# A change to a kernel

A Trainium2 kernel in raw Bass. Each change is traced through the code before it is run; then its result is given, and at the end why.

## The inputs

From the reference program:

~~~python
D_MODEL = 1024
BATCH = 1
SEQ = 256
DEPTH = 2
CONV_WIDTH = D_MODEL // 2
CONV_GROUPS = 8
CONV_K = 3
HEAD_DIM = 64
ATT_WIDTH = D_MODEL - CONV_WIDTH
ATT_HEADS = ATT_WIDTH // HEAD_DIM
IN_WIDTH = 3 * CONV_WIDTH + 3 * ATT_WIDTH
MOBA_BLOCK = 256
MOBA_TOPK = 3
QUERY_CHUNK = 32
ROPE_THETA = 10000.0
N_GROUPS = 4
EXPERTS_PER_GROUP = 4
N_EXPERTS = N_GROUPS * EXPERTS_PER_GROUP
TOP_K_IN_GROUP = 2
D_FF_EXPERT = D_MODEL // 4
EPS = 1e-6
NEG = -1e30
kernel_name = "hymba_conv_moba_hmoe_adaln"
_drawn_inputs = setup_inputs
def setup_inputs(seed: int = 0) -> dict:
    key = jax.random.key(seed)
    ks = jax.random.split(key, 24)
    f32 = jnp.float32
    D, L = D_MODEL, DEPTH
    def nrm(k, shape, s):
        return jax.random.normal(k, shape, f32) * s
    x = jax.random.normal(ks[0], (BATCH, SEQ, D), f32)
    c = jax.random.normal(ks[1], (BATCH, D), f32)
    offset = jax.random.randint(ks[2], (BATCH, 1), 0, 4096, dtype=jnp.int32)
    positions = offset + jnp.arange(SEQ, dtype=jnp.int32)[None, :]
    return {
        "x": x,
        "c": c,
        "positions": positions,
        "norm1_g": 1.0 + nrm(ks[3], (L, D), 0.02),
        "norm2_g": 1.0 + nrm(ks[4], (L, D), 0.02),
        "w_ada": nrm(ks[5], (L, D, 6 * D), 0.5 * D ** -0.5),
        "b_ada": nrm(ks[6], (L, 6 * D), 0.02),
        "w_in": nrm(ks[7], (L, D, IN_WIDTH), D ** -0.5),
        "conv_w": nrm(ks[8], (L, CONV_K, CONV_WIDTH), CONV_K ** -0.5),
        "q_norm_g": 1.0 + nrm(ks[9], (L, HEAD_DIM), 0.02),
        "k_norm_g": 1.0 + nrm(ks[10], (L, HEAD_DIM), 0.02),
        "conv_out_g": 1.0 + nrm(ks[11], (L, CONV_WIDTH), 0.02),
        "attn_out_g": 1.0 + nrm(ks[12], (L, ATT_WIDTH), 0.02),
        "w_out": nrm(ks[13], (L, D, D), D ** -0.5),
        "w_router_group": nrm(ks[14], (L, D, N_GROUPS), D ** -0.5),
        "b_router_group": nrm(ks[15], (L, N_GROUPS), 0.01),
        "w_router_expert": nrm(ks[16], (L, D, N_EXPERTS), D ** -0.5),
        "b_router_expert": nrm(ks[17], (L, N_EXPERTS), 0.01),
        "w_gate": nrm(ks[18], (L, N_EXPERTS, D, D_FF_EXPERT), D ** -0.5),
        "w_up": nrm(ks[19], (L, N_EXPERTS, D, D_FF_EXPERT), D ** -0.5),
        "w_down": nrm(ks[20], (L, N_EXPERTS, D_FF_EXPERT, D), D_FF_EXPERT ** -0.5),
    }
def setup_inputs(seed=0):
    import zlib
    import numpy as np
    out = dict(_drawn_inputs(seed))
    spreads = {}
    factors = {'norm1_g': 4.453,
     'norm2_g': 4.272,
     'q_norm_g': 8.0,
     'k_norm_g': 8.0,
     'conv_out_g': 6.026,
     'attn_out_g': 6.671,
     'b_router_group': 6.695,
     'b_router_expert': 8.0}
    for name, (base, spread) in spreads.items():
        noise = np.random.default_rng([zlib.crc32(name.encode()), seed]).standard_normal(out[name].shape)
        drawn = base * np.exp(spread * noise) if base else spread * noise
        out[name] = __import__('jax').numpy.asarray(drawn.astype(out[name].dtype))
    for name, factor in factors.items():
        out[name] = (out[name] * factor).astype(out[name].dtype)
    return out
~~~

## The kernel

This version passes the check below. Parts that the changes do not touch are left out, as marked.

~~~python
from contextlib import ExitStack
import concourse.bass as bass
import numpy as np
from concourse import mybir
ALU = mybir.AluOpType
ACT = mybir.ActivationFunctionType
AX = mybir.AxisListType
F32 = mybir.dt.float32
F32R = mybir.dt.float32r
I32 = mybir.dt.int32
P = 128
EPS = 1e-6
NEG = -1e30
# ... lines 14 to 20 left out
RING = 4
# ... lines 22 to 24 left out
def trunk(nc, x, c, positions, norm1_g, norm2_g, w_ada, b_ada, w_in, conv_w, q_norm_g, k_norm_g,
          conv_out_g, attn_out_g, w_out, w_rg, b_rg, w_re, b_re, w_gate, w_up, w_down, out):
    _, S, D = x.shape
    L = norm1_g.shape[0]
# ... lines 29 to 32 left out
    NE, _, F = w_gate.shape[1:]
    NG = w_rg.shape[2]
    EG = NE // NG
    NR = NG + NE
    T = S // P
    KD = D // P
# ... lines 39 to 42 left out
    UL = 16 + 3 * NE
# ... lines 44 to 53 left out
    with ExitStack() as ctx:
        def sb(name, shape, dt=F32):
            return ctx.enter_context(nc.sbuf_tensor(name, shape, dt))
        def sem(name):
            return ctx.enter_context(nc.semaphore(name))
        ps = ctx.enter_context(nc.psum_tensor("ps", [P, 8, 512], F32))
# ... lines 60 to 62 left out
        mod_rows = sb("mod_rows", [P, D])
        gates = sb("gates", [P, 2, D])
        res = sb("res", [P, T, D])
        act_hi = sb("act_hi", [P, KD, S], F32R)
        act_lo = sb("act_lo", [P, KD, S], F32R)
        tokmaj = sb("tokmaj", [P, T, D])
# ... lines 69 to 78 left out
        ones = sb("ones", [P, P])
# ... lines 80 to 98 left out
        mod_t = sb("mod_t", [P, 2, 2, KD])
        mod_b = sb("mod_b", [P, L, 6, KD])
        stat = sb("stat", [P, 64])
        rt = sb("rt", [P, 10, T, NR])
        rank = sb("rank", [P, NE])
        combine = sb("combine", [P, T, NE])
# ... lines 105 to 113 left out
        before = sb("before", [P, P])
        slots = sb("slots", [P, P])
        slot_of = sb("slot_of", [P, T, NG])
        cw = sb("cw", [P, NE])
        over = sb("over", [P, NG])
        over_any = sb("over_any", [P, 2])
        over_i = sb("over_i", [P, L, 2], I32)
# ... lines 121 to 130 left out
        unit_used = sem("unit_used")
        const_ready = sem("const_ready")
        rowsel_ready = sem("rowsel_ready")
        crep_ready = sem("crep_ready")
        ada_used = sem("ada_used")
        acc_done = sem("acc_done")
# ... lines 137 to 142 stand in the diff
        rstd_root = sem("rstd_root")
        xn_ready = sem("xn_ready")
        xT_done = sem("xT_done")
        hf_ready = sem("hf_ready")
        act_ready = sem("act_ready")
# ... lines 148 to 169 left out
        row_done = sem("row_done")
# ... lines 171 to 176 left out
        rexp_in = sem("rexp_in")
# ... lines 178 to 188 left out
        hg_ready = sem("hg_ready")
# ... lines 190 to 215 left out
        dve_step = sem("dve_step")
# ... lines 217 to 228 left out
        place_of = {v: q for q, v in enumerate(vectors)}
# ... lines 230 to 258 left out
        def _(sp):
# ... lines 260 to 278 left out
            def quarter(j):
                (l, which), b, u = vectors[j // 4], j // 2 % 2, j % 2
                c0 = which * D + b * 512
                return [(raw[:, slot_of_unit[("a", j)], :].rearrange("p (k n) -> p k n", k=4),
                         ada_v[l, :, 4 * u:4 * u + 4, c0:c0 + 512])]
            def extra_loads(l):
                sp.wait_ge(over_known, l + 1)
                with sp.If(sp.value_load(over_i[0:1, l, 0:1], min_val=0, max_val=1) > 0):
                    first = sp.value_load(over_i[0:1, l, 1:2], min_val=0, max_val=NG - 1) * EG
                    sp.wait_ge(unit_used, l * UL + 16)
# ... lines 289 to 317 left out
            sp.wait_ge(res_ready, L)
            sp.dma_start(out_v, res[:, :, :]).then_inc(out_done, 16)
            sp.wait_ge(out_done, 16)
        @block.gpsimd
        def _(pool):
# ... lines 323 to 339 left out
            for a in (0, 256):
                last = pool.affine_select(out=mask[:, a:a + P], in_=mask[:, a:a + P], compare_op=ALU.is_ge,
                                          fill=NEG, base=0, pattern=[[-1, P]], channel_multiplier=1)
            last.then_inc(const_ready, 1)
        @block.scalar
        def _(act):
            steps = [0]
            def link(ins):
                steps[0] += 1
                ins.then_inc(act_step, 1)
                act.wait_ge(act_step, steps[0])
# ... lines 351 to 353 left out
            act.dma_start(res[:, :, :], x_v).then_inc(x_in_sb, 16)
# ... lines 355 to 372 left out
            def split(n):
                r = slot_of_unit[("w", n)]
                act.wait_ge(raw_full[r], landed[("w", n)])
                if n >= RING:
                    act.wait_ge(unit_used, n - RING + 1)
                act.activation(whi[:, n % RING, :], raw[:, r, :], ACT.Copy).then_inc(hi_done, 1)
            def ahead(n):
                if n < NU:
                    split(n)
            def ada_out(v, b):
                q = place_of[v]
                act.wait_ge(acc_done, 2 * q + b + 1)
                if b == 0 and q > 0:
                    act.wait_ge(mod_used, q)
                act.activation(mod_rows[:, b * 512:(b + 1) * 512], ps[:, 6, :], ACT.Copy
                               ).then_inc(mod_evac, 1)
            def gate_biases(l):
                if l > 0:
                    act.wait_ge(res_ready, l)
                for h in range(2):
                    c0 = (3 * h + 2) * D
                    act.dma_start(gates[:, h, :], b_ada[l, c0:c0 + D].partition_broadcast(P)
                                  ).then_inc(gate_bias, 16)
            def norm_root(m):
                for t in range(T):
                    act.wait_ge(rstd_sum, T * m + t + 1)
                    act.activation(stat[:, 2 + t:3 + t], stat[:, t:t + 1], ACT.Sqrt, scale=1.0 / D,
                                   bias=eps_col).then_inc(rstd_root, 1)
            def norm_evac(m):
                act.wait_ge(mod_ready, m + 1)
                for bank in range(4):
                    act.wait_ge(xT_done, 4 * m + bank + 1)
                    for j in (2 * bank, 2 * bank + 1):
                        ins = act.activation(hf[:, j, :], ps[:, bank, (j % 2) * S:(j % 2 + 1) * S],
                                             ACT.Identity, scale=mod_t[:, m % 2, 1, j:j + 1],
                                             bias=mod_t[:, m % 2, 0, j:j + 1])
                    ins.then_inc(hf_ready, 1)
            act.wait_ge(c_in, 16)
            eps_col = stat[:, 63:64]
            act.wait_ge(crep_ready, 1)
            link(act.activation(stat[:, 40:40 + KD], c_col[:, :], ACT.Silu))
# ... lines 414 to 427 stand in the diff
                m = 2 * l
                if l > 0:
                    norm_root(m)
                    norm_evac(m)
                gate_biases(l)
                split(n0 + 4)
                split(n0 + 5)
                for w in range(2):
                    act.wait_ge(unit_used, n0 + 2 * w + 2)
                    bank = (4, 0)[w]
                    for t in range(T):
                        ins = act.activation(tokmaj[:, t, w * AW:(w + 1) * AW], ps[:, bank + t, :],
                                             ACT.Copy)
                    ins.then_inc(proj_evac, 1)
                    ada_out((l, 2), w)
                    if w == 0:
                        split(n0 + 6)
                        split(n0 + 7)
                split(n0 + 8)
                split(n0 + 9)
                act.wait_ge(unit_used, n0 + 6)
                act.activation(v_sb[:, :, :], ps[:, 2:4, :], ACT.Copy).then_inc(proj_evac, 1)
                act.wait_ge(qk_sum, l + 1)
                act.activation(stat[:, 4:36], stat[:, 4:36], ACT.Sqrt, scale=1.0 / HD,
                               bias=eps_col).then_inc(qk_root, 1)
                act.wait_ge(unit_used, n0 + 8)
                act.activation(cb[:, :, :], ps[:, 4:6, :].rearrange("p a (b s) -> p (a b) s", s=S),
                               ACT.Copy).then_inc(proj_evac, 1)
                split(n0 + 10)
                split(n0 + 11)
                ada_out((l, 3), 0)
                act.wait_ge(unit_used, n0 + 10)
# ... lines 460 to 462 left out
                for w in range(2):
                    act.wait_ge(qkT_done, 2 * l + w + 1)
                    bank = (4, 0)[w]
# ... lines 466 to 469 left out
                def exps(u):
                    act.wait_ge(max_ready, 4 * l + u + 1)
                    for h in (2 * u, 2 * u + 1):
                        for t in range(T):
                            cols = slice(0, P) if t == 0 else slice(P, 384)
                            ins = act.activation(work[:, h // 4, h % 4, cols], work[:, h // 4, h % 4, cols],
                                                 ACT.Exp, bias=stat[:, 4 + 8 * t + h:5 + 8 * t + h],
                                                 accum_out=stat[:, 20 + 8 * t + h:21 + 8 * t + h])
# ... lines 478 to 522 left out
                def group_in(g):
                    if g > 0:
                        act.wait_ge(group_ready, 2 * (NG * l + g))
                    for k in range(KD):
# ... lines 527 to 531 left out
                        if k % 4 == 3:
                            ins.then_inc(hg_ready, 1)
                group_in(0)
                split(n0 + 18)
                act.wait_ge(rexp_in, 2 * l + 1)
                act.activation(rt[:, 8, :, 0:NG], rt[:, 8, :, 0:NG], ACT.Exp).then_inc(rexp_out, 1)
                act.wait_ge(rexp_in, 2 * l + 2)
                act.activation(stat[:, 36:38], stat[:, 36:38], ACT.Exp).then_inc(rexp_out, 1)
# ... lines 540 to 544 left out
                for e in range(NE):
                    E = l * NE + e
                    act.wait_ge(unit_used, n0 + 16 + gu_unit(e, 1) + 1)
# ... lines 548 to 554 left out
                    if e >= 2:
                        act.wait_ge(unit_used, n0 + 16 + down_unit(e - 2) + 1)
# ... lines 557 to 581 left out
        def _(dve):
            steps = [0]
            def link(ins):
                steps[0] += 1
                ins.then_inc(dve_step, 1)
                dve.wait_ge(dve_step, steps[0])
# ... lines 588 to 592 left out
            def split(n):
                dve.wait_ge(hi_done, n + 1)
                dve.tensor_tensor(wlo[:, n % RING, :], raw[:, slot_of_unit[("w", n)], :],
                                  whi[:, n % RING, :].bitcast(F32), ALU.subtract).then_inc(lo_done, 1)
            def ahead(n):
                if n < NU:
                    split(n)
            def token_stat(m, t):
                dve.tensor_tensor_reduce(out=tokmaj[:, t, :], in0=res[:, t, :], in1=res[:, t, :],
                                         scale=1.0, scalar=0.0, op0=ALU.mult, op1=ALU.add,
                                         accum_out=stat[:, t:t + 1]).then_inc(rstd_sum, 1)
# ... lines 604 to 609 left out
            dve.memset(stat[:, 63:64], EPS).then_inc(crep_ready, 1)
            link(dve.memset(rowsel[:, :], 0.0))
            for q in range(4):
                last = dve.memset(rowsel[32 * q:32 * q + 1, :], 1.0)
            last.then_inc(rowsel_ready, 1)
            dve.wait_ge(x_in_sb, 16)
            for t in range(T):
                token_stat(0, t)
# ... lines 618 to 622 left out
            for t in range(T):
                last = dve.tensor_scalar(ang[:, 0, t, :], invf[:, :], pos_f[:, t:t + 1], None, ALU.mult)
            link(last)
            link(dve.tensor_scalar(ang[:, 1, :, :], ang[:, 0, :, :], 1.0 / (2 * np.pi), TOP_MAGIC,
                                   ALU.mult, ALU.add))
            link(dve.tensor_scalar(ang[:, 2, :, :], ang[:, 1, :, :], -TOP_MAGIC, None, ALU.add))
            for part in (TWO_PI_A, TWO_PI_B, TWO_PI_C):
                link(dve.scalar_tensor_tensor(out=ang[:, 0, :, :], in0=ang[:, 2, :, :], scalar=-float(part),
                                              in1=ang[:, 0, :, :], op0=ALU.mult, op1=ALU.add))
            link(dve.tensor_scalar(ang[:, 1, :, :], ang[:, 0, :, :], float(np.pi / 2), None, ALU.add))
            link(dve.tensor_scalar(ang[:, 2, :, :], ang[:, 1, :, :], float(np.pi), None, ALU.is_gt))
            link(dve.scalar_tensor_tensor(out=ang[:, 1, :, :], in0=ang[:, 2, :, :], scalar=-float(2 * np.pi),
                                          in1=ang[:, 1, :, :], op0=ALU.mult, op1=ALU.add))
# ... lines 636 to 638 left out
            link(dve.tensor_copy(r_hi[:, :, :, :], r_w[:, :, :, :]))
            link(dve.tensor_tensor(r_lo[:, :, :, :], r_w[:, :, :, :], r_hi[:, :, :, :].bitcast(F32),
                                   ALU.subtract))
            dve.wait_ge(crep_ready, 4)
            def modulation(a):
# ... lines 644 to 658 stand in the diff
                g2 = gates[:, h, :].rearrange("p (a b) -> p a b", a=2)
                dve.tensor_tensor(g2, g2, ps[:, 6:8, :], ALU.add).then_inc(gate_ready, 1)
            def activation_parts(m, banks):
                for bank in banks:
                    dve.wait_ge(hf_ready, 4 * m + bank + 1)
                    js = slice(2 * bank, 2 * bank + 2)
# ... lines 665 to 680 stand in the diff
                if l > 0:
                    for t in range(T):
# ... lines 683 to 690 stand in the diff
                        split(n)
                for w in range(2):
                    for s in range(2):
                        for half in range(2):
                            hs = slice(half * HH, half * HH + HH)
                            ins = dve.tensor_tensor(
                                trig[:, s, :, w, hs], sincos[:, 1 - s, :, :],
                                g_qk[:, l, w, hs].unsqueeze(1).to_broadcast([P, T, HH]), ALU.mult)
                link(ins)
                split(n0 + 4)
                split(n0 + 5)
                split(n0 + 6)
                split(n0 + 7)
                dve.wait_ge(proj_evac, 5 * l + 2)
                for t in range(T):
                    link(dve.tensor_tensor(wflat[:, t * 1024:(t + 1) * 1024], tokmaj[:, t, :],
                                           tokmaj[:, t, :], ALU.mult))
                dve.tensor_reduce(stat[:, 4:36], wflat[:, 0:2048].rearrange("p (h d) -> p h d", d=HD),
                                  AX.X, ALU.add).then_inc(qk_sum, 1)
                split(n0 + 8)
                split(n0 + 9)
                gate_add(l, 0)
                dve.wait_ge(qk_root, l + 1)
                link(dve.reciprocal(stat[:, 4:36], stat[:, 4:36]))
                for t in range(T):
                    qk = tokmaj[:, t, :].rearrange("p (h d) -> p h d", d=HD)
                    link(dve.tensor_tensor(qk, qk, stat[:, 4 + 16 * t:20 + 16 * t].unsqueeze(2)
                                           .to_broadcast([P, 2 * H, HD]), ALU.mult))
                    parts = [wflat[:, s * 1024:(s + 1) * 1024] for s in range(2)]
                    for s in range(2):
                        for w in range(2):
                            ins = dve.tensor_tensor(
                                parts[s][:, w * AW:(w + 1) * AW].rearrange("p (h d) -> p h d", d=HD),
                                tokmaj[:, t, w * AW:(w + 1) * AW].rearrange("p (h d) -> p h d", d=HD),
# ... lines 725 to 735 left out
                dve.wait_ge(unit_used, n0 + 12)
# ... lines 737 to 741 left out
                def softmax_max(u):
# ... lines 743 to 748 left out
                    for t in range(T):
                        cols = slice(0, P) if t == 0 else slice(P, 384)
# ... lines 751 to 776 left out
                dve.tensor_tensor(cc[:, :, :], cc[:, :, :], cb[:, :, :], ALU.mult).then_inc(yconv_ready, 1)
                heads_out(0)
                heads_out(1)
                split(n0 + 14)
                split(n0 + 15)
# ... lines 782 to 785 left out
                for j in range(KC):
                    ins = dve.scalar_tensor_tensor(out=cc[:, j, :], in0=cc[:, j, :],
                                                   scalar=g_conv[:, l, j:j + 1], in1=cb[:, 1, :],
                                                   op0=ALU.mult, op1=ALU.mult)
                link(ins)
                link(dve.tensor_copy(act_hi[:, 0:KC, :], cc[:, :, :]))
                dve.tensor_tensor(act_lo[:, 0:KC, :], cc[:, :, :], act_hi[:, 0:KC, :].bitcast(F32),
                                  ALU.subtract).then_inc(ymc_ready, 1)
                modulation(2 * l + 1)
                heads_out(3)
                dve.wait_ge(yatt_raw, 4 * (l + 1))
                for t in range(T):
                    ins = dve.tensor_tensor_reduce(out=tokmaj[:, t, AW:2 * AW], in0=tokmaj[:, t, 0:AW],
                                                   in1=tokmaj[:, t, 0:AW], scale=1.0, scalar=0.0,
                                                   op0=ALU.mult, op1=ALU.add, accum_out=stat[:, t:t + 1])
                ins.then_inc(yatt_sum, 1)
                dve.wait_ge(yatt_root, l + 1)
                link(dve.reciprocal(stat[:, 0:2], stat[:, 2:4]))
                for t in range(T):
                    ins = dve.tensor_scalar(tokmaj[:, t, 0:AW], tokmaj[:, t, 0:AW], stat[:, t:t + 1], None,
                                            ALU.mult)
                ins.then_inc(yatt_ready, 1)
                gate_add(l, 1)
                dve.wait_ge(yf_ready, l + 1)
# ... lines 810 to 818 stand in the diff
                dve.tensor_copy(logitT, ps[0:NR, 0, 0:S]).then_inc(logitT_ready, 1)
                dve.wait_ge(logit_done, l + 1)
                lg = rt[:, 0, :, :]
                link(dve.tensor_tensor(lg, ps[:, 0, S:S + T * NR].rearrange("p (t n) -> p t n", t=T),
                                       r_b[:, l, :].unsqueeze(1).to_broadcast([P, T, NR]), ALU.add))
                def col(i):
                    return stat[:, i:i + T]
                def wide(ap, n):
                    return ap.unsqueeze(2).to_broadcast([P, T, n])
                def first_max(values, n, top, onehot):
                    link(dve.tensor_reduce(top, values, AX.X, ALU.max))
                    link(dve.tensor_tensor(onehot, values, wide(top, n), ALU.is_equal))
                    link(dve.tensor_tensor(onehot, onehot, rank[:, NE - n:NE].unsqueeze(1)
                                           .to_broadcast([P, T, n]), ALU.mult))
                    link(dve.tensor_reduce(col(50), onehot, AX.X, ALU.max))
                    link(dve.tensor_tensor(onehot, onehot, wide(col(50), n), ALU.is_equal))
                glog = lg[:, :, 0:NG]
                goh_c = rt[:, 6, :, 0:NG]
                goh, oh1, oh2, em = (rt[:, i, :, 0:n] for i, n in ((1, NG), (2, NE), (3, NE), (4, NE)))
                first_max(glog, NG, col(52), goh)
                dve.tensor_copy(goh_c, goh).then_inc(oh_ready, 1)
                dve.tensor_tensor(rt[:, 8, :, 0:NG], glog, wide(col(52), NG), ALU.subtract
                                  ).then_inc(rexp_in, 1)
                link(dve.tensor_scalar(slot_of[:, :, :], goh, -BIG, BIG, ALU.mult, ALU.add))
                dve.wait_ge(place_done, l + 1)
                link(dve.tensor_tensor(slot_of[:, :, :], slot_of[:, :, :],
                                       ps[:, 3, 0:T * NG].rearrange("p (t g) -> p t g", t=T), ALU.add))
                for g in range(NG):
                    for t in range(T):
# ... lines 848 to 855 stand in the diff
                dve.tensor_reduce(over_any[:, 0:1], over[:, :], AX.X, ALU.max)
                link(dve.tensor_tensor(rt[:, 7, 0, 0:NG], over[:, :], slots[:, 0:NG], ALU.mult))
                link(dve.tensor_reduce(over_any[:, 1:2], rt[:, 7, 0, 0:NG], AX.X, ALU.add))
                dve.tensor_copy(over_i[:, l, :], over_any[:, :]).then_inc(over_known, 1)
                link(dve.tensor_scalar(rt[:, 5, :, 0:NG], goh, -1.0, -NEG, ALU.add, ALU.mult))
                for t in range(T):
                    e4 = [rt[:, i, t, 0:NE].rearrange("p (g e) -> p g e", e=EG) for i in (4,)][0]
                    link(dve.tensor_tensor(e4, rt[:, 0, t, NG:NR].rearrange("p (g e) -> p g e", e=EG),
                                           rt[:, 1, t, 0:NG].unsqueeze(2).to_broadcast([P, NG, EG]),
                                           ALU.mult))
# ... lines 866 to 875 stand in the diff
                    cols = slice((g % 2) * P, (g % 2 + 1) * P)
                    for half in range(2):
                        dve.wait_ge(hg_ready, 2 * (NG * l + g) + half + 1)
                        ks = slice(4 * half, 4 * half + 4)
                        link(dve.tensor_copy(act_hi[:, ks, cols], hg[:, ks, :]))
                        dve.tensor_tensor(act_lo[:, ks, cols], hg[:, ks, :], act_hi[:, ks, cols].bitcast(F32),
                                          ALU.subtract).then_inc(group_ready, 1)
                def group_out(g):
                    dve.wait_ge(unit_used, n0 + 16 + down_unit(EG * g + EG - 1) + 1)
                    if g > 0:
                        dve.wait_ge(scatter_done, T * (NG * l + g))
                    dve.tensor_tensor(y_sb.rearrange("p (a b) -> p a b", a=2), ps[:, 4:6, :],
                                      gates[:, 1, :].rearrange("p (a b) -> p a b", a=2), ALU.mult
                                      ).then_inc(y_ready, 1)
                def spread_in(g, t):
                    dve.wait_ge(scatter_done, T * (NG * l + g) + t + 1)
                    row = res[:, t, :].rearrange("p (a b) -> p a b", a=2)
                    bank = spread_bank(g, t)
# ... lines 894 to 899 stand in the diff
                dve.wait_ge(rexp_out, 2 * l + 2)
                link(dve.tensor_scalar(col(60), stat[:, 36:38], 1.0, None, ALU.add))
                link(dve.tensor_tensor(col(60), col(60), col(58), ALU.mult))
                link(dve.reciprocal(col(60), col(60)))
                link(dve.tensor_tensor(stat[:, 38:40], stat[:, 36:38], col(60), ALU.mult))
                link(dve.tensor_tensor(oh1, oh1, wide(col(60), NE), ALU.mult))
                link(dve.tensor_tensor(oh2, oh2, wide(stat[:, 38:40], NE), ALU.mult))
# ... lines 907 to 912 stand in the diff
                for e in range(NE):
                    E = l * NE + e
                    g = e // EG
                    dve.wait_ge(sil_done, E + 1)
                    if e >= 2:
                        dve.wait_ge(hidT_done, E - 1)
                    dve.scalar_tensor_tensor(out=hid[:, e % 2, :], in0=ps[:, e % 2, F:2 * F],
                                             scalar=cw[:, e:e + 1], in1=sil[:, e % 2, :],
                                             op0=ALU.mult, op1=ALU.mult).then_inc(hid_ready, 1)
                    if e % EG == 0 and g > 0:
# ... lines 923 to 938 stand in the diff
                with dve.If(dve.value_load(over_i[0:1, l, 0:1], min_val=0, max_val=1) > 0):
                    dve.wait_ge(scatter_used, T * NG * (l + 1))
                    dve.wait_ge(selT_ready, l + 1)
                    for t in range(T):
                        x_link(dve.tensor_tensor(rt[:, 7, t, 0:NG], slot_of[:, t, :], over[:, :], ALU.mult))
                    x_link(dve.tensor_scalar(rt[:, 9, 0, 0:NG], over[:, :], -BIG, BIG, ALU.mult, ALU.add))
                    for t in range(T):
                        x_link(dve.tensor_tensor(rt[:, 7, t, 0:NG], rt[:, 7, t, 0:NG], rt[:, 9, 0, 0:NG], ALU.add))
                    x_link(dve.tensor_reduce(over_any[:, 0:T], rt[:, 7, :, 0:NG], AX.X, ALU.min))
                    for t in range(T):
                        x_link(dve.tensor_scalar(sel[:, 0, t, :], slots[:, :], over_any[:, t:t + 1], -float(P),
                                               ALU.subtract, ALU.is_equal))
                        x_link(dve.tensor_tensor(rt[:, 9, t, 0:NE].rearrange("p (e g) -> p e g", g=NG),
                                               combine[:, t, :].rearrange("p (g e) -> p e g", g=NG),
                                               over[:, :].unsqueeze(1).to_broadcast([P, EG, NG]), ALU.mult))
                        ins = dve.tensor_reduce(rt[:, 7, t, 0:EG],
                                                rt[:, 9, t, 0:NE].rearrange("p (e g) -> p e g", g=NG),
                                                AX.X, ALU.add)
# ... lines 957 to 960 left out
                    for i in range(EG):
                        dve.wait_ge(x_sil, EG * l + i + 1)
                        dve.scalar_tensor_tensor(out=hid[:, 0, :], in0=ps[:, 0, F:2 * F], scalar=cw[:, i:i + 1],
                                                 in1=sil[:, 0, :], op0=ALU.mult, op1=ALU.mult
                                                 ).then_inc(x_hid, 1)
                    dve.wait_ge(x_used, 3 * EG * (l + 1))
                    dve.tensor_tensor(y_sb.rearrange("p (a b) -> p a b", a=2), ps[:, 4:6, :],
                                      gates[:, 1, :].rearrange("p (a b) -> p a b", a=2), ALU.mult
                                      ).then_inc(x_y, 1)
                    for t in range(T):
                        dve.wait_ge(x_back, T * l + t + 1)
                        row = res[:, t, :].rearrange("p (a b) -> p a b", a=2)
                        dve.tensor_tensor(row, row, ps[:, 6:8, :], ALU.add).then_inc(x_added, 1)
# ... lines 974 to 982 left out
        def _(pe):
            def wait_unit(n):
                pe.wait_ge(lo_done, n + 1)
                r = n % RING
                return whi[:, r, :], wlo[:, r, :]
            def ada_acc(v, b):
                q = place_of[v]
                if q > 0 or b > 0:
                    pe.wait_ge(mod_evac, 2 * q + b)
# ... lines 992 to 1001 left out
                        ins.then_inc(ada_used, 1)
                ins.then_inc(acc_done, 1)
            def ada_sum(v):
                q = place_of[v]
# ... lines 1006 to 1013 stand in the diff
                    for n in range(2):
                        ins = pe.matmul(ps[:, 6 + n, :], rowsel[:, :], mod_rows[:, n * 512:(n + 1) * 512],
                                        start=True, stop=True)
                ins.then_inc(mod_used, 1)
            def transposes(m):
                for t in range(T):
                    pe.wait_ge(xn_ready, T * m + t + 1)
                    for bank in range(4):
                        for j in (2 * bank, 2 * bank + 1):
                            ins = pe.transpose(ps[:, bank, (j % 2) * S + t * P:(j % 2) * S + (t + 1) * P],
                                               tokmaj[:, t, j::KD], ident[:, :])
# ... lines 1025 to 1032 left out
            ada_sum((0, 0))
# ... lines 1034 to 1036 left out
            ada_sum((0, 1))
            for l in range(L):
                n0 = l * UL
                if l > 0:
                    transposes(2 * l)
                for i in range(3):
                    bank = (4, 0, 2)[i]
                    for half in range(2):
# ... lines 1045 to 1053 left out
                        ins.then_inc(unit_used, 1)
# ... lines 1055 to 1057 left out
                def conv_block(i, bank):
                    for half in range(2):
# ... lines 1060 to 1068 left out
                        ins.then_inc(unit_used, 1)
                def qk_transposes(w):
                    bank = (4, 0)[w]
# ... lines 1072 to 1094 left out
                def scores(u):
                    for h, bank, _ in heads(u):
                        rows = slice((h % 2) * HD, (h % 2) * HD + HD)
                        for t in range(T):
                            cols = slice(0, P) if t == 0 else slice(P, 384)
# ... lines 1100 to 1109 left out
                def values(u):
                    pe.wait_ge(pT_ready, 4 * l + u + 1)
                    for h, bank, p in heads(u):
                        vs = slice(h * HD, (h + 1) * HD)
                        y0, y1 = slice(384, 384 + HD), slice(384 + HD, 384 + 2 * HD)
                        pe.matmul(ps[:, bank, y0], p[:, 0:P], v_sb[:, 0, vs], start=True, stop=True)
                        pe.matmul(ps[:, bank, y1], p[:, P:2 * P], v_sb[:, 0, vs], start=True, stop=False)
                        ins = pe.matmul(ps[:, bank, y1], p[:, 2 * P:3 * P], v_sb[:, 1, vs], start=False,
# ... lines 1118 to 1133 left out
                ada_sum((l, 4))
# ... lines 1135 to 1137 left out
                pe.wait_ge(yatt_raw, 4 * l + 2)
                for j in range(KC):
                    ins = pe.matmul(ps[:, 4, 0:S], ones[:, :], cb[:, j, :], start=(j == 0), stop=(j == KC - 1))
                ins.then_inc(csum_done, 1)
                probs_T(3)
# ... lines 1143 to 1160 stand in the diff
                pe.wait_ge(yatt_raw, 4 * (l + 1))
                for t in range(T):
                    out_proj(0, t)
                pe.wait_ge(yatt_ready, l + 1)
                for j in range(KC):
                    for t in range(T):
                        a0 = (j % 2) * S + t * P
                        ins = pe.transpose(ps[:, 4 + j // 2, a0:a0 + P], tokmaj[:, t, j:AW:KC], ident[:, :])
                ins.then_inc(yT_done, 1)
                if l + 1 < L:
                    ada_acc((l + 1, 0), 0)
# ... lines 1172 to 1180 stand in the diff
                transposes(2 * l + 1)
                if l + 1 < L:
                    ada_acc((l + 1, 1), 1)
                rw = (r_hi, r_lo)
                pe.wait_ge(xT_done, 4 * (2 * l + 2))
                pe.wait_ge(hf_ready, 4 * (2 * l + 1) + 1)
# ... lines 1187 to 1196 left out
                                       ident[0:NR, 0:NR])
                ins.then_inc(logit_done, 1)
                pe.wait_ge(oh_ready, l + 1)
                goh = rt[:, 6, :, 0:NG]
                pe.matmul(ps[:, 3, 0:T * NG], before[:, :], goh, start=True, stop=False, skip_group_check=True)
                pe.matmul(ps[:, 3, NG:2 * NG], ones[:, :], goh[:, 0, :], start=False, stop=True,
                          skip_group_check=True).then_inc(place_done, 1)
                for t in range(T):
# ... lines 1205 to 1215 stand in the diff
                    for k in range(KD):
                        for t in range(T):
                            ins = pe.matmul(ps[:, 6 + k // 4, (k % 4) * P:(k % 4 + 1) * P],
                                            tokmaj[:, t, k::KD], sel[:, g, t, :],
                                            start=(t == 0), stop=(t == T - 1))
                        if k % 4 == 3:
                            ins.then_inc(gather_done, 1)
                def scatter(g, t):
                    pe.wait_ge(y_ready, NG * l + g + 1)
                    if g < NG - 1:
                        pe.wait_ge(hg_ready, 2 * (NG * l + g + 1))
                    bank = spread_bank(g, t)
                    if t > 0 and bank == 6:
                        pe.wait_ge(scatter_used, T * (NG * l + g) + t)
                    for n in range(2):
                        ins = pe.matmul(ps[:, bank + n, :], selT[:, g, t, :], y_sb[:, n * 512:(n + 1) * 512],
                                        start=True, stop=True)
                    ins.then_inc(scatter_done, 1)
                def gate_up(e, half):
                    E = l * NE + e
# ... lines 1236 to 1242 left out
                    cols = slice((g % 2) * P, (g % 2 + 1) * P)
                    for kk in range(4):
                        k = 4 * half + kk
                        for p, (pa, pw) in enumerate(PASSES):
                            ins = pe.matmul(
                                ps[:, e % 2, :], acts[pa][:, k, cols],
# ... lines 1249 to 1251 left out
                def hid_transpose(e):
                    E = l * NE + e
# ... lines 1254 to 1259 left out
                def down(e):
                    E = l * NE + e
# ... lines 1262 to 1269 left out
                    for kk in range(2):
                        for p, (pa, pw) in enumerate(PASSES):
                            for n in range(2):
                                c0 = kk * D + n * 512
                                ins = pe.matmul(ps[:, 4 + n, :], hT[pa][:, e % 2, kk, :],
                                                w[pw][:, c0:c0 + 512], start=(i == 0 and kk == 0 and p == 0),
                                                stop=(i == EG - 1 and kk == 1 and p == 2))
                    ins.then_inc(unit_used, 1)
                pe.wait_ge(sel_ready, NG * l + 1)
                gather(0)
                pe.wait_ge(sel_ready, NG * (l + 1))
                for g in range(NG):
                    for t in range(T):
                        i = T * g + t
# ... lines 1284 to 1289 stand in the diff
                for g in range(NG):
                    for t in range(T):
                        ins = pe.matmul(ps[:, 3, 16 + EG * g:16 + EG * (g + 1)], sel[:, g, t, :],
                                        combine[:, t, EG * g:EG * (g + 1)], start=(t == 0), stop=(t == T - 1))
                ins.then_inc(cw_done, 1)
                for e in range(NE):
                    g, i = e // EG, e % EG
                    if e + 1 < NE:
                        gate_up(e + 1, 0).then_inc(unit_used, 1)
                    hid_transpose(e)
                    if e + 1 < NE:
                        gate_up(e + 1, 1).then_inc(unit_used, 1)
# ... lines 1302 to 1309 left out
                with pe.If(pe.value_load(over_i[0:1, l, 0:1], min_val=0, max_val=1) > 0):
                    pe.wait_ge(x_sel, l + 1)
                    pe.wait_ge(scatter_used, T * NG * (l + 1))
                    for k in range(KD):
                        for t in range(T):
                            pe.matmul(ps[:, 6 + k // 4, (k % 4) * P:(k % 4 + 1) * P], tokmaj[:, t, k::KD],
# ... lines 1316 to 1324 left out
                    for i in range(EG):
# ... lines 1326 to 1342 left out
                        for kk in range(2):
                            for n in range(2):
                                c0 = kk * D + n * 512
# ... lines 1346 to 1364 left out
def kernel(**inputs):
# ... lines 1366 to 1369 left out
    for name in _INS:
        a = np.ascontiguousarray(inputs[name])
        arrays[f"in_{name}_dram"] = a
        args.append(nc.dram_tensor(f"in_{name}_dram", a.shape, mybir.dt.from_np(a.dtype),
                                   kind="ExternalInput").ap())
# ... lines 1375 to 1379 left out
~~~

## The check

Each version is built for the chip and then run in the instruction-level simulator with its race detector on. The run must end, and the outputs must be finite and agree with the reference within bounds. A version can fail by a data race, a semaphore race, a deadlock, NaN or inf, wrong values, a read of memory that it has not written, or a refusal by the build. The simulator fills memory that was never written with NaN and refuses most reads of bytes that still belong to an earlier tile.

## Change 1, to the kernel above

~~~diff
--- before.py
+++ after.py
@@ -137,6 +137,7 @@
         mod_evac = sem("mod_evac")
         mod_used = sem("mod_used")
         mod_ready = sem("mod_ready")
+        shift_ready = sem("shift_ready")
         gate_done = sem("gate_done")
         gate_ready = sem("gate_ready")
         rstd_sum = sem("rstd_sum")
@@ -414,14 +415,15 @@
             act.activation(c_rep[:, :, :], stat[:, 40:40 + KD].unsqueeze(2).to_broadcast([P, KD, 32]),
                            ACT.Copy).then_inc(crep_ready, 1)
             norm_root(0)
-            ada_out((0, 0), 0)
+            for b in range(2):
+                ada_out((0, 0), b)
             act.wait_ge(crep_ready, 3)
             act.activation(sincos[:, :, :, :], ang[:, 0:2, :, :], ACT.Sin).then_inc(crep_ready, 1)
-            ada_out((0, 0), 1)
             for b in range(2):
                 ada_out((0, 1), b)
+            split(0)
             norm_evac(0)
-            for n in range(RING):
+            for n in range(1, RING):
                 split(n)
             for l in range(L):
                 n0 = l * UL
@@ -644,15 +646,22 @@
                 l, h = a // 2, a % 2
                 dve.wait_ge(mod_used, place_of[(l, 3 * h + 1)] + 1)
                 if a >= 2:
-                    if h == 0:
-                        dve.wait_ge(hf_ready, 4 * (a - 1))
-                    else:
-                        dve.wait_ge(hg_ready, 2 * NG * l)
+                    dve.wait_ge(hg_ready, 2 * NG * l)
                 link(dve.tensor_tensor(mod_t[:, h, :, :], ps[:, 7, 0:2 * KD].rearrange("p (v k) -> p v k", v=2),
                                        mod_b[:, l, 3 * h:3 * h + 2, :], ALU.add))
+                scaled(l, h)
+            def scaled(l, h):
                 dve.scalar_tensor_tensor(out=mod_t[:, h, 1, :], in0=mod_t[:, h, 1, :], scalar=1.0,
                                          in1=g_norm[:, h, l, :], op0=ALU.add, op1=ALU.mult
                                          ).then_inc(mod_ready, 1)
+            def next_shift(l):
+                dve.wait_ge(mod_used, place_of[(l + 1, 0)] + 1)
+                dve.tensor_tensor(mod_t[:, 0, 0, :], ps[:, 7, 0:KD], mod_b[:, l + 1, 0, :], ALU.add
+                                  ).then_inc(shift_ready, 1)
+            def next_scale(l):
+                dve.wait_ge(mod_used, place_of[(l + 1, 1)] + 1)
+                link(dve.tensor_tensor(mod_t[:, 0, 1, :], ps[:, 1, 0:KD], mod_b[:, l + 1, 1, :], ALU.add))
+                scaled(l + 1, 0)
             def gate_add(l, h):
                 dve.wait_ge(mod_used, place_of[(l, 3 * h + 2)] + 1)
                 dve.wait_ge(gate_bias, 32 * (l + 1))
@@ -665,16 +674,16 @@
                     link(dve.tensor_copy(act_hi[:, js, :], hf[:, js, :]))
                     dve.tensor_tensor(act_lo[:, js, :], hf[:, js, :], act_hi[:, js, :].bitcast(F32),
                                       ALU.subtract).then_inc(act_ready, 1)
-            def residual(l, t):
-                if t == 0:
-                    dve.wait_ge(row_done, l + 1)
-                else:
-                    dve.wait_ge(unit_used, l * UL + 16)
-                link(dve.tensor_tensor(tokmaj[:, t, :].rearrange("p (a b) -> p a b", a=2),
-                                       ps[:, 2 * t:2 * t + 2, :],
-                                       gates[:, 0, :].rearrange("p (a b) -> p a b", a=2), ALU.mult))
-                link(dve.tensor_tensor(res[:, t, :], res[:, t, :], tokmaj[:, t, :], ALU.add))
-                token_stat(2 * l + 1, t)
+            def residual(l, t, n):
+                cols = slice(n * 512, (n + 1) * 512)
+                link(dve.tensor_tensor(tokmaj[:, t, cols], ps[:, 2 * t + n, :], gates[:, 0, cols], ALU.mult))
+                link(dve.tensor_tensor(res[:, t, cols], res[:, t, cols], tokmaj[:, t, cols], ALU.add))
+            def half_stat(t, n, out):
+                cols = slice(n * 512, (n + 1) * 512)
+                return dve.tensor_tensor_reduce(out=tokmaj[:, t, cols], in0=res[:, t, cols], in1=res[:, t, cols],
+                                                scale=1.0, scalar=0.0, op0=ALU.mult, op1=ALU.add,
+                                                accum_out=out)
+            split(0)
             modulation(0)
             for l in range(L):
                 n0 = l * UL
@@ -683,8 +692,6 @@
                         token_stat(2 * l, t)
                     token_scale(2 * l)
                 activation_parts(2 * l, range(0, 2))
-                if l == 0:
-                    split(0)
                 activation_parts(2 * l, range(2, 4))
                 if l == 0:
                     for n in range(1, RING):
@@ -810,9 +817,20 @@
                 link(dve.tensor_copy(act_hi[:, KC:KD, :], hf[:, KC:KD, :]))
                 dve.tensor_tensor(act_lo[:, KC:KD, :], hf[:, KC:KD, :], act_hi[:, KC:KD, :].bitcast(F32),
                                   ALU.subtract).then_inc(yma_ready, 1)
+                if l + 1 < L:
+                    next_shift(l)
                 dve.wait_ge(gate_ready, 2 * l + 1)
-                for t in range(T):
-                    residual(l, t)
+                dve.wait_ge(row_done, 2 * l + 1)
+                for n in range(2):
+                    residual(l, 0, n)
+                token_stat(2 * l + 1, 0)
+                dve.wait_ge(row_done, 2 * l + 2)
+                residual(l, 1, 0)
+                half_stat(1, 0, stat[:, 1:2])
+                dve.wait_ge(unit_used, l * UL + 16)
+                residual(l, 1, 1)
+                link(half_stat(1, 1, stat[:, 60:61]))
+                dve.tensor_tensor(stat[:, 1:2], stat[:, 1:2], stat[:, 60:61], ALU.add).then_inc(rstd_sum, 1)
                 token_scale(2 * l + 1)
                 activation_parts(2 * l + 1, range(4))
                 dve.wait_ge(logitT_done, l + 1)
@@ -848,8 +866,6 @@
                         ins = dve.tensor_scalar(sel[:, g, t, :], slots[:, :], slot_of[:, t, g:g + 1], None,
                                                 ALU.is_equal)
                     ins.then_inc(sel_ready, 1)
-                if l + 1 < L:
-                    modulation(2 * l + 2)
                 split(n0 + 16)
                 dve.wait_ge(count_done, l + 1)
                 link(dve.tensor_scalar(over[:, :], ps[:, 2, 0:NG], float(P), None, ALU.is_gt))
@@ -866,10 +882,6 @@
                     link(dve.tensor_tensor(e4, e4, rt[:, 5, t, 0:NG].unsqueeze(2)
                                            .to_broadcast([P, NG, EG]), ALU.add))
                 first_max(em, NE, col(54), oh1)
-                link(dve.scalar_tensor_tensor(out=em, in0=oh1, scalar=10 * NEG, in1=em, op0=ALU.mult,
-                                              op1=ALU.add))
-                first_max(em, NE, col(56), oh2)
-                dve.tensor_tensor(stat[:, 36:38], col(56), col(54), ALU.subtract).then_inc(rexp_in, 1)
                 def group_parts(g):
                     if g >= 2:
                         dve.wait_ge(unit_used, n0 + 16 + gu_unit(EG * (g - 1) - 1, 1) + 1)
@@ -894,6 +906,10 @@
                     dve.tensor_tensor(row, row, ps[:, bank:bank + 2, :], ALU.add).then_inc(scatter_used, 1)
                 group_parts(0)
                 split(n0 + 17)
+                link(dve.scalar_tensor_tensor(out=em, in0=oh1, scalar=10 * NEG, in1=em, op0=ALU.mult,
+                                              op1=ALU.add))
+                first_max(em, NE, col(56), oh2)
+                dve.tensor_tensor(stat[:, 36:38], col(56), col(54), ALU.subtract).then_inc(rexp_in, 1)
                 split(n0 + 18)
                 dve.wait_ge(rexp_out, 2 * l + 1)
                 link(dve.tensor_reduce(col(58), rt[:, 8, :, 0:NG], AX.X, ALU.add))
@@ -907,6 +923,8 @@
                 dve.tensor_tensor(combine[:, :, :], oh1, oh2, ALU.add).then_inc(comb_ready, 1)
                 split(n0 + 19)
                 split(n0 + 20)
+                if l + 1 < L:
+                    next_scale(l)
                 dve.wait_ge(cw_done, l + 1)
                 link(dve.tensor_copy(cw[:, :], ps[:, 3, 16:16 + NE]))
                 dve.wait_ge(gate_ready, 2 * l + 2)
@@ -923,16 +941,19 @@
                         group_out(g - 1)
                     if e % EG == 2 and g + 1 < NG:
                         group_parts(g + 1)
-                    ahead(n0 + 16 + 3 * e + 5)
+                    if e < NE - 1:
+                        ahead(n0 + 16 + 3 * e + 5)
                     dve.wait_ge(hidT_hi_done, E + 1)
                     dve.tensor_tensor(hidT_lo[:, e % 2, :, :], ps[:, 2, 0:2 * P].rearrange("p (k s) -> p k s", k=2),
                                       hidT_hi[:, e % 2, :, :].bitcast(F32), ALU.subtract).then_inc(hidT_ready, 1)
                     if e % EG < T and g > 0:
                         spread_in(g - 1, e % EG)
-                    ahead(n0 + 16 + 3 * e + 6)
                     if e < NE - 1:
+                        ahead(n0 + 16 + 3 * e + 6)
                         ahead(n0 + 16 + 3 * e + 7)
+                ahead((l + 1) * UL + 2)
                 group_out(NG - 1)
+                ahead((l + 1) * UL + 3)
                 for t in range(T):
                     spread_in(NG - 1, t)
                 dve.wait_ge(over_known, l + 1)
@@ -1006,8 +1027,9 @@
                 kind = v[1] % 3
                 pe.wait_ge(mod_evac, 2 * q + 2)
                 if kind < 2:
+                    bank, c0 = (1, 0) if v[0] > 0 and v[1] == 1 else (7, kind * KD)
                     for j in range(KD):
-                        ins = pe.matmul(ps[:, 7, kind * KD + j:kind * KD + j + 1], mod_rows[:, j::KD],
+                        ins = pe.matmul(ps[:, bank, c0 + j:c0 + j + 1], mod_rows[:, j::KD],
                                         rowsel[:, 0:1], start=True, stop=True)
                 else:
                     pe.wait_ge(mod_ready, 2 * v[0] + v[1] // 3 + 1)
@@ -1143,18 +1165,18 @@
                 ada_acc((l, 5), 1)
                 values(3)
                 ada_sum((l, 5))
-                def out_proj(s, t):
+                def out_proj(s, t, ns=range(2), last=True):
                     for half in range(2):
                         w = wait_unit(n0 + 12 + 2 * s + half)
                         for kk in range(2):
                             k = 4 * s + 2 * half + kk
                             for p, (pa, pw) in enumerate(PASSES):
-                                for n in range(2):
+                                for n in ns:
                                     c0 = kk * D + n * 512
                                     ins = pe.matmul(ps[:, 2 * t + n, :], acts[pa][:, k, t * P:(t + 1) * P],
                                                     w[pw][:, c0:c0 + 512], start=(k == 0 and p == 0),
                                                     stop=(k == KD - 1 and p == 2))
-                        if t == T - 1:
+                        if t == T - 1 and last:
                             ins.then_inc(unit_used, 1)
                     return ins
                 pe.wait_ge(ymc_ready, l + 1)
@@ -1172,9 +1194,10 @@
                     ada_acc((l + 1, 0), 1)
                     ada_sum((l + 1, 0))
                 pe.wait_ge(yma_ready, l + 1)
-                for t in range(T):
-                    ins = out_proj(1, t)
-                    if t < T - 1:
+                out_proj(1, 0).then_inc(row_done, 1)
+                for n in range(2):
+                    ins = out_proj(1, 1, range(n, n + 1), last=(n == 1))
+                    if n == 0:
                         ins.then_inc(row_done, 1)
                 if l + 1 < L:
                     ada_acc((l + 1, 1), 0)
@@ -1205,11 +1228,10 @@
                     ins = pe.matmul(ps[:, 2, 0:NG], ones[:, :], goh[:, t, :], start=(t == 0),
                                     stop=(t == T - 1))
                 ins.then_inc(count_done, 1)
-                if l + 1 < L:
-                    ada_sum((l + 1, 1))
                 def gather(g):
                     if g == 0 and l + 1 < L:
-                        pe.wait_ge(mod_ready, 2 * l + 3)
+                        pe.wait_ge(mod_evac, 2 * place_of[(l + 1, 1)] + 2)
+                        pe.wait_ge(shift_ready, l + 1)
                     if g > 0:
                         pe.wait_ge(scatter_used, T * (NG * l + g - 1))
                         pe.wait_ge(hg_ready, 2 * (NG * l + g))
@@ -1284,6 +1306,8 @@
                         ins = pe.transpose(ps[:, 4 + i // 4, (i % 4) * P:(i % 4 + 1) * P], sel[:, g, t, :],
                                            ident[:, :])
                 ins.then_inc(selT_done, 1)
+                if l + 1 < L:
+                    ada_sum((l + 1, 1))
                 gate_up(0, 0).then_inc(unit_used, 1)
                 gate_up(0, 1).then_inc(unit_used, 1)
                 pe.wait_ge(comb_ready, l + 1)
~~~

### Trace

1. Hunks in order.
- New semaphore `shift_ready`.
- ACT prologue: `ada_out((0,0),1)` moves before the Sin, and `split(0)` before `norm_evac(0)`.
- DVE `modulation` keeps only its `hg_ready` wait. `next_shift` reads ps bank 7 cols 0:8 and writes `mod_t[:,0,0,:]`. `next_scale` reads ps bank 1 cols 0:8 and writes `mod_t[:,0,1,:]`.
- `residual` goes by 512-column halves. `half_stat` uses stat 1 and 60. DVE `split(0)` moves before `modulation(0)`.
- `next_shift(l)` is placed after `yma_ready`. `row_done` thresholds become 2l+1 and 2l+2.
- `modulation(2l+2)` is removed. The second `first_max` moves after `split(n0+17)`. `next_scale(l)` follows `split(n0+20)`.
- The last `ahead` calls move around `group_out(NG-1)`.
- PE: `ada_sum` of (l+1,1) targets bank 1. `out_proj` takes `ns`. `gather(0)` waits on `mod_evac` and `shift_ready`. `ada_sum((l+1,1))` moves to just before `gate_up(0,0)`.

2. Prologue. Does the earlier `ada_out((0,0),1)` block ACT for ever? It waits acc_done 2 and needs ada_acc((0,0),1), which waits mod_evac 1 from the previous ada_out. The Sin feeds only the DVE wait `crep_ready, 4`, so no cycle shows. The DVE `split(0)` waits hi_done 1, and ACT issues its `split(0)` before waiting for mod_ready, so the orders match. The SP load order of unit 0 is left out.

3. mod_ready counts. Layer 0: modulation(0) gives 1, modulation(1) gives 2, and next_scale(0) through `scaled(1,0)` gives 3. norm_evac(2) waits for 3. The shift was written by `next_shift`, earlier on DVE, and `link` in next_scale waits on a later instruction of the same strict FIFO queue. The old readers of mod_t[:,0] are norm_evac(0), whose hf_ready 4 was waited in `activation_parts(0, ...)`. That also covers the dropped hf_ready wait.

4. Bank 7. ada_sum((1,0)) writes cols 0:8 and increments mod_used, and next_shift waits for it. PE then writes banks 0 to 3 in `out_proj` and the transposes, bank 6 in ada_acc, bank 0 for logits, bank 3 for places and bank 2 for counts. The next printed write of bank 7 is gather(0), which waits `shift_ready, l + 1`. Its other new wait, mod_evac 2q+2, covers ACT's read of bank 6. Bank 7 is ordered.

5. Residual. row_done gets 1 after out_proj(1,0) and 2 after the n=0 pass of row 1. DVE reads banks 0 and 1 at 2l+1, bank 2 at 2l+2, and bank 3 at unit_used n0+16. PE is writing bank 3 while DVE reads bank 2, and those are different banks. Units n0+14 and n0+15 stay in the ring until the n=1 pass, where `last` is true and each half increments once, so the count is still 2. The start flag is only at k=0, so the second pass accumulates correctly. `half_stat` writes tokmaj after the linked residual read it. stat[:,60:61] is linked before the final add, and stat 1 was written before that link in FIFO order. rstd_sum still gets two increments per norm.

6. Tail `ahead`. At e=15 the old arguments were n0+66 and n0+67, which equal (l+1)*64+2 and +3 with UL=16+48=64. The new lines use the same numbers in the same order. The second now follows group_out(3), whose wait on down(15) gives unit_used n0+64, which PE reaches without unit n0+67.

7. Moved `rexp_in`. ACT waits for 2l+2 after group_in(0) and split(n0+18). DVE's group_parts(0) needs hg_ready from group_in(0), and DVE's split(n0+17) needs an earlier ACT split. Neither needs rexp_out of the second kind. em, oh1 and oh2 sit in rt planes 4, 2 and 3, apart from plane 8. This closes.

8. Bank 1, write side. Before ada_sum((1,1)) bank 1 held the transposes of norm 1, read by ACT in norm_evac. PE has waited oh_ready, which DVE gives after `activation_parts(2l+1, range(4))` waited for all hf_ready. So the write is ordered after the old readers, and next_scale waits mod_used before reading.

9. Bank 1, read side. What stops PE from overwriting cols 0:8 before `next_scale` reads them? PE order in layer 0:
- ada_sum((1,1)) into bank 1, then gate_up(0,0) and gate_up(0,1) into bank 0.
- `pe.wait_ge(comb_ready, l + 1)`, then the cw matmuls into bank 3 and cw_done.
- e=0: `gate_up(e + 1, 0)`, whose output is `ps[:, e % 2, :]` with e=1, that is bank 1, all 512 columns.

DVE order: `combine` increments comb_ready, then split(n0+19), split(n0+20), next_scale(l), and only then `dve.wait_ge(cw_done, ...)`.

So comb_ready comes before next_scale and does not cover it.

10. Could the ring order it? Each expert step takes three units: gate_up(0) has 16 and 17, gate_up(1) has 18 and 19, down(0) has 20. gate_up(1,0) therefore needs `lo_done` n0+19, which DVE's split(n0+18) gives before `combine`. gate_up(1,1) needs n0+20, from split(n0+19), also before next_scale. The group's activations come from group_parts(0), earlier still. Of these units, the reverse chain reaches a gate_up only for unit 20: ACT's split waits unit_used n0+17, i.e. gate_up(0,0), which orders nothing after next_scale.

11. Could a wait inside gate_up cover it? Seven lines there are left out. A wait for a bank's previous expert would be on hid_ready, and at E=1 there is none: hid_ready 1 itself follows next_scale, but bank 1 does not need expert 0. The printed bank-0/1 users before this change needed no wait for e=1, and apart from the read's own `dve_step`, for which only DVE waits, the diff adds no increment after next_scale's bank read except mod_ready 3, which gather(0) no longer waits for. No printed PE wait before gate_up(1,0) uses that value.

12. Timing. After comb_ready, DVE has two fp32 subtractions of 2048 columns; the Trainium skill's VectorE page gives about 2.3 µs for such a tensor_tensor. PE has only eight small cw matmuls before gate_up(1,0), if unit 18's split is ready, and it is. PE is likely to be writing bank 1 before or during the read. The PSUM page calls a TensorE write with a VectorE read in one bank and quadrant a collision, and also wants the bank guarded by a semaphore. Even without overlap, start=True would replace the scale sums.

13. Weighing. The counts, moved splits, bank 7, half statistics and tail all close. What remains is bank 1: `next_scale`'s read `ps[:, 1, 0:KD]` against gate_up(1,0)'s write in layer 0. It would be reported as a data race before any wrong output is compared. The unseen lines of gate_up are the one thing that could close it. The forecast is a data race.

Verdict before the run: it fails with a data race (chance of passing: 25 in 100).

### Result

The version failed with a data race.

~~~text
PsumBankConflict: PSUM bank conflict (core 0): DVE READ(ps) and the earlier PE WRITE(ps) both use PSUM bank 1, partitions 0-31, and nothing orders them: the earlier instruction is PE instruction #925 and engine DVE is only synchronized with PE instructions through #898.
Prior Instruction I-4153 :  PE Matmult out=[dt.float32@ps_set+512:[[4096, 128], [1, 512]]] in=[dt.float32r@whi_set+4608:[[8192, 128], [1024, 2], [1, 256]], dt.float32r@act_hi_set+512:[[2048, 128], [1, 128]]] start_tensor_calc=False stop_tensor_calc=False tile_size=(128, 128) tile_position=(0, 0) 
Current Instruction I-2164 : DVE TensorTensor wait:S[mod_used]>=8 out=[dt.float32@mod_t_set+8:[[32, 128], [1, 8]]] in=[dt.float32@ps_set+512:[[4096, 128], [1, 8]], dt.float32@mod_b_set+56:[[96, 128], [1, 8]]] op=AluOpType.add  update:S[dve_step]++1
~~~

## Trying a fix

Steps 9 to 13 found this: DVE instruction I-2164 is `next_scale` reading `ps[:, 1, 0:KD]`, and PE instruction #925 is the earlier-run write of `gate_up(1, 0)`. PE must wait `mod_ready` 2l+3 before that write; at `comb_ready` it was too early.

~~~diff
--- before.py
+++ after.py
@@ -1317,4 +1317,6 @@
                                         combine[:, t, EG * g:EG * (g + 1)], start=(t == 0), stop=(t == T - 1))
                 ins.then_inc(cw_done, 1)
+                if l + 1 < L:
+                    pe.wait_ge(mod_ready, 2 * l + 3)
                 for e in range(NE):
                     g, i = e // EG, e % EG
~~~

`scaled` raises `mod_ready` to 2l+3 after the linked bank 1 read, so `gate_up(1, 0)` follows that read. `next_scale` needs `mod_used` from the earlier `ada_sum((l + 1, 1))`, and unit n0+20 needs only `gate_up(0, 0)`, so no cycle shows. The next increment follows the wait. The remaining risks are the left-out ACT order around units n0+19 and n0+20, and a second fault hidden behind the early stop; both look small. Chance of passing: 86 in 100.

The patched version passed the check.

The pass confirms that a `mod_ready` wait before `gate_up(1, 0)` orders the bank 1 pair, and the left-out ACT order that the forecast guessed at made no deadlock; the patched version was not run on a chip. The patch cures the fault at the write. It gives up the overlap of `gate_up(1, 0)` with DVE's `split(n0 + 19)`, `split(n0 + 20)` and `next_scale`. Calling `next_scale(l)` before `combine` would also put the read ahead of `comb_ready`; that version was not run.

## Why change 1 failed

Deciding rule: two engines may use one PSUM bank in the same quadrant of 32 partitions only if something orders them. The message states it, and the PSUM page of the Trainium skill shares it. On a chip, overlap raises `PSUM_COLLISION`, and a late read takes gate/up sums as scale (not run).

Before the change the sums stood in bank 7, and `gather(0)` waited `mod_ready, 2 * l + 3`.

The trace in hindsight. Step 9 decided it, and step 10 rightly found that the ring does not order the pair.

Step 12's "start=True would replace the scale sums" rested on left-out lines of `gate_up`. Step 11 counts seven left-out lines in `gate_up`, but a second gap, lines 1249 to 1251, makes ten. Its doubt about unseen waits is settled: the message shows that none orders the pair. Step 1 says that `modulation` keeps only its `hg_ready` wait, but it keeps its `mod_used` wait too; nothing here turns on that. Steps 2 and 7 also leaned on unprinted lines; the patched version leaves those parts alone and passes.

To carry over. When a PSUM result moves to another bank and its reader moves later, find the next writer of that bank in PE order and check that a wait, or a chain of waits, puts it after the read has completed. The increment waited for may be the read's own or one that is ordered after it. Here `comb_ready` came before it.
